# A change to a kernel

A Trainium2 kernel in raw Bass for eight cores. Each change is traced through the code before it is run; then its result is given, and at the end why.

## The inputs

From the reference program:

~~~python
D_MODEL = 1024
BATCH = 16
SEQ = 256
DEPTH = 2
DEC_BATCH = 4
DEC_SEQ = 2048
GRID_W = 64
N_DIR = 2
S5_WIDTH = D_MODEL // 2
S5_GROUP_CH = 16
S5_GROUPS = S5_WIDTH // S5_GROUP_CH
S5_STATE = 64
GLA_WIDTH = D_MODEL // 2
GLA_HEADS = 4
GLA_DV = GLA_WIDTH // GLA_HEADS
GLA_DK = GLA_DV // 2
GLA_KEY_WIDTH = GLA_HEADS * GLA_DK
GLA_GATE_RANK = 16
GLA_GATE_NORM = 16.0
GLA_CHUNK = 32
EPS = 1e-6
IN_WIDTHS = (S5_WIDTH, S5_WIDTH, GLA_KEY_WIDTH, GLA_KEY_WIDTH, GLA_WIDTH, GLA_WIDTH, GLA_GATE_RANK, D_MODEL, D_MODEL)
D_IN = sum(IN_WIDTHS)
def setup_inputs(seed: int = 0) -> dict:
    key = jax.random.key(seed)
    ks = jax.random.split(key, 32)
    nrm = lambda i, shape, s=1.0: s * jax.random.normal(ks[i], shape, jnp.float32)
    d = D_MODEL
    lam_im_base = math.pi * jnp.arange(S5_STATE, dtype=jnp.float32)
    return {
        'x_prompt': nrm(0, (BATCH, SEQ, d)),
        'x_sample': nrm(1, (DEC_BATCH, DEC_SEQ, d)),
        'c': nrm(2, (DEC_BATCH, d)),
        'state_s5_re': nrm(3, (DEC_BATCH, DEPTH, N_DIR, S5_GROUPS, S5_STATE), 0.3),
        'state_s5_im': nrm(4, (DEC_BATCH, DEPTH, N_DIR, S5_GROUPS, S5_STATE), 0.3),
        'state_gla': nrm(5, (DEC_BATCH, DEPTH, N_DIR, GLA_HEADS, GLA_DK, GLA_DV), 0.3),
        'c_ctx': nrm(6, (d,)),
        'norm_g': 1.0 + nrm(7, (DEPTH, d), 0.02),
        'w_mod': nrm(8, (DEPTH, d, 3 * d), d ** -0.5),
        'b_mod': nrm(9, (DEPTH, 3 * d), 0.02),
        'w_in': nrm(10, (DEPTH, d, D_IN), d ** -0.5),
        'gla_wg_up': nrm(11, (DEPTH, N_DIR, GLA_GATE_RANK, GLA_KEY_WIDTH), GLA_GATE_RANK ** -0.5),
        'gla_bg': nrm(12, (DEPTH, N_DIR, GLA_KEY_WIDTH), 0.1),
        'gla_norm_g': 1.0 + nrm(13, (DEPTH, GLA_WIDTH), 0.02),
        's5_lam_re': -0.5 + nrm(14, (DEPTH, N_DIR, S5_GROUPS, S5_STATE), 0.01),
        's5_lam_im': lam_im_base + nrm(15, (DEPTH, N_DIR, S5_GROUPS, S5_STATE), 0.01),
        's5_log_dt': jax.random.uniform(ks[16], (DEPTH, N_DIR, S5_GROUPS), jnp.float32,
                                        math.log(1e-3), math.log(1e-1)),
        's5_b_re': nrm(17, (DEPTH, S5_GROUPS, S5_STATE, S5_GROUP_CH), (2 * S5_GROUP_CH) ** -0.5),
        's5_b_im': nrm(18, (DEPTH, S5_GROUPS, S5_STATE, S5_GROUP_CH), (2 * S5_GROUP_CH) ** -0.5),
        's5_c_re': nrm(19, (DEPTH, S5_GROUPS, S5_GROUP_CH, S5_STATE), S5_STATE ** -0.5),
        's5_c_im': nrm(20, (DEPTH, S5_GROUPS, S5_GROUP_CH, S5_STATE), S5_STATE ** -0.5),
        's5_d': nrm(21, (DEPTH, S5_WIDTH)),
        'w_glu': nrm(22, (DEPTH, S5_WIDTH, S5_WIDTH), S5_WIDTH ** -0.5),
        'b_glu': nrm(23, (DEPTH, S5_WIDTH), 0.02),
        'w_pa': nrm(24, (DEPTH, S5_WIDTH, d), S5_WIDTH ** -0.5),
        'w_pb': nrm(25, (DEPTH, GLA_WIDTH, d), GLA_WIDTH ** -0.5),
        'w_o': nrm(26, (DEPTH, d, d), d ** -0.5),
        'final_norm_g': 1.0 + nrm(27, (d,), 0.02),
    }
~~~

## The kernel

This version passes the check below. Parts that the changes do not touch are left out, as marked.

~~~python
import math
import numpy as np
from contextlib import ExitStack
import concourse.bass as bass
import concourse.mybir as mybir
from concourse.bass_utils import run_bass_kernel_spmd
F32 = mybir.dt.float32
BF16 = mybir.dt.bfloat16
I32 = mybir.dt.int32
AF = mybir.ActivationFunctionType
ALU = mybir.AluOpType
AP = bass.AP
D = 1024
DIN = 4624
DEPTH = 2
NSEG = 8
T = NSEG * 256
NT = T // 128
NTT = T // 512
NR = T // 16
NK = 24
RING = 7
NROW = T // 64
NP = NROW + 64
MAGIC = 12582912.0
TWO_PI = 2.0 * math.pi
class Stream:
    def __init__(self, sem, name, step, known):
        self.sem, self.name, self.step, self.n = sem, name, step, 0
        self.known = known
        self.at = {}
    def inc(self, ins, *key):
        self.n += self.step
        self.at[key] = self.n
        ins.then_inc(self.sem, self.step)
        return ins
    def value(self, key):
        if key in self.at:
            return self.at[key]
        return self.known[self.name][key] if self.known is not None else 1
class Eng:
# ... lines 42 to 44 left out
    def wait_ge(self, st, *key):
        v = st.value(key)
        if self.seen.get(st.name, 0) < v:
            self.i.wait_ge(st.sem, v)
            self.seen[st.name] = v
    def on(self, ins, st, *key):
        v = st.value(key)
        if self.seen.get(st.name, 0) < v:
            ins._wait_ge(st.sem, v)
            self.seen[st.name] = v
        return ins
def build(known=None):
# ... lines 57 to 59 left out
    def stream(name, step=1):
        streams[name] = Stream(es.enter_context(nc.semaphore(name)), name, step, known)
        return streams[name]
    pe, act, dve, pool, sp = Eng(nc.tensor), Eng(nc.scalar), Eng(nc.vector), Eng(nc.gpsimd), Eng(nc.sync)
    def din(name, shape):
        return nc.dram_tensor(name, list(shape), F32, kind="ExternalInput")
    def dout(name, shape):
        return nc.dram_tensor(name, list(shape), F32, kind="ExternalOutput")
# ... lines 68 to 89 left out
    xs_d = nc.dram_tensor("xs_scr", [128, 8 * T], F32, kind="Internal")
    TB_Bt = [nc.dram_tensor("tb_bt%d" % l, [128, 16384], BF16, kind="Internal") for l in range(DEPTH)]
# ... lines 92 to 95 left out
    class Region:
        def __init__(self, start):
            self.top = start
        def __call__(self, name, cols, dt, parts=128):
            off = self.top
            self.top = off + (cols * size[dt] + 31) // 32 * 32
            return nc.alloc_sbuf_tensor_at(name, [parts, cols], dt, offset=off)
    def V(t, rowlen, off, dims, p0=0, np_=128):
        return AP(t, p0 * rowlen + off, [[rowlen, np_]] + [list(d) for d in dims])
# ... lines 105 to 107 left out
    WBF = [keep("wbf%d" % i, 2048, BF16) for i in range(RING)]
# ... lines 109 to 120 left out
    modv = keep("modv", 24, F32)
    gs = keep("gs", 8, F32)
    gate_l = keep("gate_l", 8, F32)
    fng = keep("fng", 8, F32)
# ... lines 125 to 127 left out
    vecs = [keep("vecs%d" % l, 44, F32) for l in range(DEPTH)]
    PH = keep.top
# ... lines 130 to 132 left out
    r = Region(PH)
    XT = [r("xt%d" % i, 8 * 512, F32) for i in range(2)]
    sq0 = r("sq0", 8 * 512, BF16)
    rstd0 = r("rstd0", 512, F32)
    rstmp0 = r("rstmp0", 512, F32)
# ... lines 138 to 142 left out
    pidx = r("pidx", 2 + NP, F32)
    freq = r("freq", 2, F32)
# ... lines 145 to 158 stand in the diff
            b = lambda n, c, dt: r(n + tag, c, dt)
            self.Tz = [b("Tz_m%d" % i, 3072, BF16) for i in range(2)]
# ... lines 161 to 164 left out
            self.Bc = b("Bc", 512, F32)
            self.Cc = b("Cc", 512, F32)
# ... lines 167 to 190 left out
    Bt = r("Bt", 16384, BF16)
# ... lines 192 to 214 left out
    nbg = r("nbg", 4, F32)
# ... lines 216 to 235 left out
    PS = [es.enter_context(nc.psum_tensor("ps%d" % i, [128, 512], F32)) for i in range(8)]
    PSB = [p.bitcast(BF16) for p in PS]
    def hTs(kt, t0, n):
        return hT[:, kt * T + t0: kt * T + t0 + n]
    s_const = stream("const")
# ... lines 241 to 247 stand in the diff
    s_pos = stream("pos")
    s_posa = stream("posa")
    s_xin = [stream("xin_%d" % i, 16) for i in range(2)]
    s_xadd = stream("xadd")
    s_xst = [stream("xst_%d" % i, 16) for i in range(2)]
    s_nsq = stream("nsq")
    s_nmm = stream("nmm")
    s_nrt = stream("nrt")
    s_nre = stream("nre")
    s_nx = stream("nx")
    s_hT = stream("hT_done")
# ... lines 259 to 266 left out
    s_tin = stream("tab_in", 16)
# ... lines 268 to 281 left out
    s_so = stream("s5_out", 16)
# ... lines 283 to 293 left out
    s_nbg = stream("nbg_v")
# ... lines 295 to 317 left out
    s_mm = stream("mg_mm")
    s_ma = stream("mg_a")
# ... lines 320 to 328 stand in the diff
    for b in range(12):
        wblk("mod", 0, b, w_mod_d, 8, b * 256, 256)
    for l in range(DEPTH):
# ... lines 332 to 343 left out
        for part, (wp, mcol) in enumerate(((w_pa_d, 2576), (w_pb_d, 3600))):
            for b in range(4):
                wblk("p%d" % part, l, b, wp, 4, b * 256, 256)
                wblk("m%d" % part, l, b, w_in_d, 8, mcol + b * 256, 256)
                if l + 1 < DEPTH:
                    k = part * 4 + b
                    for i in range(k * 12 // 8, (k + 1) * 12 // 8):
                        wblk("mod", l + 1, i, w_mod_d, 8, i * 256, 256)
        for b in range(4):
            wblk("wo", l, b, w_o_d, 8, b * 256, 256)
# ... lines 354 to 361 stand in the diff
        return w, kt, c0, n
    def w_view(name, l, i):
        w, kt, c0, n = w_shape(name, l, i)
        return WBF[ring[(name, l, i)] % RING][:, 0:kt * n].rearrange("p (k n) -> p k n", k=kt)
    def w_end(name, l, i):
        if name == "mod":
            return s_mod_mm, (l, i)
        if name == "u":
            return s_um, (l, 15)
        if name == "ga":
            return s_gam, (l, i * 2 + 1, NTT - 1)
        if name == "glu":
            return s_lm, (l, 3, NTT - 1)
        if name == "gl":
            return s_glm, (l, NTT - 1)
        if name in ("q", "k"):
            return s_qm, (l, i, name, NTT - 1)
        if name == "v":
# ... lines 380 to 385 stand in the diff
        while issued[0] <= order[(name, l, i)]:
# ... lines 387 to 404 stand in the diff
        if l == 1:
            pool.wait_ge(s_lgm, 0, 1, 1, NTT - 1)
        with nc.allow_non_contiguous_dma(reason="small"):
            s_wgu.inc(pool.i.dma_start(out=wgu.rearrange("r (d n) -> r d n", d=2), in_=wgu_d.ap()[l].rearrange("d r n -> r d n")), l)
    def pe_w(name, l, i):
        pe.wait_ge(s_win[ring[(name, l, i)] % RING], name, l, i)
        return w_view(name, l, i)
# ... lines 412 to 465 left out
        s_par.inc(s.dma_start(out=flags[:], in_=flags_d.ap()), "flags")
        s_par.inc(s.dma_start(out=condT[:], in_=cond_d.ap()), "cond")
        s_par.inc(s.dma_start(out=fng[:], in_=fng_d.ap()), "fng")
# ... lines 469 to 481 left out
    def sp_tab_in_store(l, b, i):
        jq, d, n = b // 2, b % 2, b * 2 + i
        sp.wait_ge(s_ta, l, "stg", b, i)
        dst = AP(TB_Bt[l], (jq * 4 + i * 2) * 1024 + d * 128, [[16384, 128], [256, 8], [1, 128]])
        s_tst[n % 2].inc(sp.i.dma_start(out=dst, in_=V(TAB[l].stg[n % 2], 1024, 0, [[128, 8], [1, 128]])), l, b, i)
    def sp_tab_gt_store(l, b):
        jq, d = b // 2, b % 2
        sp.wait_ge(s_tv, l, "GTc", b)
# ... lines 490 to 494 left out
    def tables_end(eng, l):
        for d in range(2):
            eng.wait_ge(s_tst[d], l, 7, d)
            eng.wait_ge(s_tgo[d], l, 6 + d)
            eng.wait_ge(s_tzo[d], l, 2 + d)
        eng.wait_ge(s_tao, l)
        eng.wait_ge(s_tp, l, "AA")
        eng.wait_ge(s_tm, l, "Z", 7, 1)
    def sp_x(tt):
        if tt >= 2:
            sp.wait_ge(s_hT, 0, tt - 2)
            sp.wait_ge(s_xst[tt % 2], tt - 2)
        src = V(x_d, 8 * T, tt * 512, [[T, 8], [1, 512]])
        s_xin[tt % 2].inc(sp.i.dma_start(out=V(XT[tt % 2], 4096, 0, [[512, 8], [1, 512]]), in_=src), tt)
    def sp_xs(tt):
        sp.wait_ge(s_xadd, tt)
        dst = V(xs_d, 8 * T, tt * 512, [[T, 8], [1, 512]])
        s_xst[tt % 2].inc(sp.i.dma_start(out=dst, in_=V(XT[tt % 2], 4096, 0, [[512, 8], [1, 512]])), tt)
    def sp_tables_in(l):
        s = sp.i
        tables_end(sp, l)
        if l == 0:
            sp.wait_ge(s_hT, 0, NTT - 1)
# ... lines 518 to 528 stand in the diff
    def sp_tables_in2(l):
        sp.wait_ge(s_xm, l, 15)
        for d in range(2):
            s_tin3.inc(sp.i.dma_start(out=GT[d][:], in_=TB_GT[l][d].ap()), l, 1 + d)
    def sp_s5_out(l):
        sp.wait_ge(s_cv, l, "end")
        s_so.inc(sp.i.dma_start(out=s5o_d.ap()[l], in_=E[1][:]), l)
# ... lines 536 to 543 left out
    def sp_gla_out(l, c, k, d):
        si = 2 * d + (k // 2) % 2
# ... lines 546 to 570 stand in the diff
        if b == 0 and l == 1:
            pe.wait_ge(s_lgv, 0, 1, 1, "KE")
            pe.wait_ge(s_ov, 0, 1, 1, NTT - 1)
        for oc in range(2):
            col = b * 2 + oc
            for kt in range(8):
# ... lines 577 to 588 stand in the diff
        pe.wait_ge(s_nsq, l, tt)
        for c in range(8):
            mm = pe.i.matmul(PS[bank][:], onesD[:], sq[:, c * 512:(c + 1) * 512], start=(c == 0), stop=(c == 7))
        s_nmm.inc(mm, l, tt)
    def act_norm_rt(l, tt, rs_tmp, rstd, bank):
        s_nrt.inc(act.on(act.i.activation(rs_tmp[:], PS[bank][:], AF.Ln, bias=eps_t[:, 0:1], scale=1.0), s_nmm, l, tt), l, tt)
        act.wait_ge(s_nrt, l, tt)
# ... lines 596 to 603 stand in the diff
        act.wait_ge(s_mod, l, "gs")
# ... lines 605 to 610 stand in the diff
    def dve_pos():
        dve.wait_ge(s_posa, "freq")
        for c in range(4):
            ins = dve.i.tensor_scalar(pang[:, c * NP:(c + 1) * NP], pidx[:, 2:2 + NP], freq[:, (c % 2):(c % 2) + 1],
                                      (c // 2) * (math.pi / 2), ALU.mult, ALU.add)
        s_pos.inc(ins, "ang")
# ... lines 617 to 620 left out
    def dve_range(st, key, t1, t2, ang):
        st.inc(dve.i.tensor_scalar(t1, ang, 1.0 / TWO_PI, MAGIC, ALU.mult, ALU.add), *key, 1)
        dve.wait_ge(st, *key, 1)
        st.inc(dve.i.tensor_scalar(t1, t1, -MAGIC, None, ALU.add), *key, 2)
        dve.wait_ge(st, *key, 2)
        st.inc(dve.i.scalar_tensor_tensor(t2, t1, -TWO_PI, ang, ALU.mult, ALU.add), *key, 3)
        dve.wait_ge(st, *key, 3)
        st.inc(dve.i.tensor_scalar(t2, t2, -math.pi, math.pi, ALU.max, ALU.min), *key)
    def dve_x(tt):
        xt = XT[tt % 2]
        dve.wait_ge(s_xin[tt % 2], tt)
        dve.wait_ge(s_pos, "pet")
        for h in range(2):
            xv = V(xt, 4096, h * 2048, [[512, 4], [64, 8], [1, 64]])
            if h == 0:
                pv = V(pet, 4 * NP, tt * 8, [[NP, 4], [1, 8], [0, 64]])
            else:
                pv = V(pet, 4 * NP, NROW, [[NP, 4], [0, 8], [1, 64]])
            ins = dve.i.tensor_tensor(xv, xv, pv, ALU.add)
        s_xadd.inc(ins, tt)
    def dve_tables(l):
# ... lines 642 to 650 left out
        for comp, dst in ((0, t.lrd), (1, t.th)):
            op(v.tensor_tensor(V(dst, 32, 0, [[16, 2], [1, 16]]), V(t.lam, 64, comp * 16, [[32, 2], [1, 16]]),
# ... lines 653 to 658 left out
            op(v.tensor_tensor(V(t.mag, W // 2, d * 384, [[NK, 16], [1, NK]]), V(t.lrd, 32, d * 16, [[1, 16], [0, NK]]), kb, ALU.mult), "mag", d)
# ... lines 660 to 672 stand in the diff
        half = [[16, 2], [1, 16]]
        w1, w2 = V(t.Ddg, 512, 0, half), V(t.Ddg, 512, 32, half)
        w3, den = V(t.Ddg, 512, 64, half), V(t.Ddg, 512, 96, half)
        op(v.tensor_scalar(w1, are, -1.0, None, ALU.add), "z1")
        op(v.tensor_tensor(den, lr, lr, ALU.mult), "z2")
        op(v.tensor_tensor(w2, li, li, ALU.mult), "z3")
        op(dve.on(v.tensor_tensor(den, den, w2, ALU.add), s_tv, l, "z3"), "z4")
# ... lines 680 to 682 left out
        op(dve.on(v.tensor_tensor(w2, w2, w3, ALU.add), s_tv, l, "z7"), "z8")
# ... lines 684 to 688 left out
        dve.wait_ge(s_tv, l, "zoh")
# ... lines 690 to 709 stand in the diff
            q = [[m, 4], [16, nk], [1, 16]]
# ... lines 711 to 717 stand in the diff
        def toeplitz(b, g2):
# ... lines 719 to 727 left out
            op(dve.on(v.tensor_tensor(tzv, V(t.Ddg, 512, 0, t128) if d == 0 else tzv, V(t.tz1, 512, 0, t128), ALU.add), s_tv, l, "tz1", b, g2), "tz", b, g2)
            dve.wait_ge(s_tv, l, "tz", b, g2)
        for b in range(9):
            for i in range(2):
                if b < 8:
                    d = b % 2
                    if b >= 2:
                        dve.wait_ge(s_tm, l, "Z", b - 2, 1)
                        if i == 1:
# ... lines 737 to 751 stand in the diff
            act.wait_ge(s_ov, 0, 1, 1, NTT - 1)
            act.wait_ge(s_om, 0, 1, 1, NTT - 1)
        s_ta.inc(act.on(act.i.activation(t.ldt[:], t.ldt[:], AF.Exp), s_par2[l], "all"), l, "dt")
        yield
# ... lines 756 to 758 left out
        yield
        yield
        for b in range(-1, 8):
            for i in range(2):
                if b >= 0:
                    jq, d, n = b // 2, b % 2, b * 2 + i
                    act.wait_ge(s_tm, l, "Bt", b, i)
                    if n >= 2:
                        act.wait_ge(s_tst[n % 2], l, (n - 2) // 2, i)
                    for comp in range(2):
                        ins = act.i.copy(V(t.stg[n % 2], 1024, comp * 64, [[256, 4], [128, 2], [1, 64]]), V(PSB[6], 1024, comp * 128, [[256, 4], [64, 2], [1, 64]]))
# ... lines 770 to 774 left out
    def pe_tables(l):
        t = TAB[l]
        for _ in range(3):
            yield
        for b in range(-1, 8):
            for i in range(2):
                if b >= 0:
                    d = b % 2
                    pe.wait_ge(s_tv, l, "BtT", b)
# ... lines 784 to 792 left out
                    pe.wait_ge(s_tv, l, "GTc", b)
                    pe.wait_ge(s_tv, l, "GTp", b)
# ... lines 795 to 807 left out
    def sp_tables(l):
        for _ in range(3):
            yield
        for b in range(-1, 8):
            for i in range(2):
# ... lines 813 to 818 left out
                yield
        sp_tab_tz_store(l, 3)
        sp.wait_ge(s_tp, l, "AA")
        s_tao.inc(sp.i.dma_start(out=TB_A[l].ap(), in_=TAB[l].AA[:]), l)
# ... lines 823 to 828 stand in the diff
    def pe_u(l):
        if l == 1:
# ... lines 831 to 837 stand in the diff
        wv = [pe_w("u", l, wb) for wb in range(2)]
        pe.wait_ge(s_hT, l, NTT - 1)
        for s in range(16):
            if s >= 8:
                pe.wait_ge(s_uea if s % 2 == 0 else s_uev, l, s - 8)
            for wb in range(2):
                for kt in range(8):
                    mm = pe.i.matmul(PS[s % 8][:, wb * 256:(wb + 1) * 256], V(hT, 8 * T, kt * T + s, [[16, 128]]), wv[wb][:, kt, :], start=(kt == 0), stop=(kt == 7))
# ... lines 846 to 854 left out
    def s5_space(eng, l):
# ... lines 856 to 862 stand in the diff
            tables_end(eng, 0)
            eng.wait_ge(s_tv, 0, "tz", 7, 1)
            eng.wait_ge(s_nx, 0, NTT - 1)
            for tt in range(NTT):
                eng.wait_ge(s_xst[tt % 2], tt)
            eng.wait_ge(s_hT, 0, NTT - 1)
# ... lines 869 to 880 left out
    def pe_x(l):
        pe.wait_ge(s_tin, l)
# ... lines 883 to 911 left out
    def dve_chain(l):
# ... lines 913 to 919 left out
        if l == 1:
            dve.wait_ge(s_so, 0)
# ... lines 922 to 961 left out
    def pe_ga(l):
        for q in range(16):
            oc, tt = q // 4, q % 4
            wv = pe_w("ga", l, oc // 2)
# ... lines 966 to 972 left out
    def act_ga(l, q):
        oc, tt = q // 4, q % 4
        act.wait_ge(s_gam, l, oc, tt)
# ... lines 976 to 1028 left out
    def pe_glu(l):
        wv = pe_w("glu", l, 0)
        pe.wait_ge(s_yte, l, 3, 1)
        for q in range(16):
            oc, tt = q // 4, q % 4
# ... lines 1034 to 1038 left out
    def act_glu(l):
        for q in range(16):
            oc, tt = q // 4, q % 4
            act.wait_ge(s_lm, l, oc, tt)
# ... lines 1043 to 1045 left out
    def dve_glu(l):
        for q in range(16):
            oc, tt = q // 4, q % 4
            o = oc * T + tt * 512
            sg_ = sgtA[q % 2]
            s_lv.inc(dve.on(dve.i.tensor_tensor(sg_[:], yT[:, o:o + 512], sg_[:], ALU.mult), s_la, l, oc, tt), l, "t", q)
            s_lv.inc(dve.on(dve.i.tensor_tensor(ya[:, o:o + 512], ya[:, o:o + 512], sg_[:], ALU.mult), s_lv, l, "t", q), l, oc, tt)
    def pe_gla_in(l):
        wv = pe_w("gl", l, 0)
        for tt in range(NTT):
            pe.wait_ge(s_la, l, 2 + tt // 4, tt % 4)
            for kt in range(8):
                mm = pe.i.matmul(PS[tt][0:16, :], wv[:, kt, :], hTs(kt, tt * 512, 512), start=(kt == 0), stop=(kt == 7))
            s_glm.inc(mm, l, tt)
    def act_gla_in(l):
        act.wait_ge(s_lv, l, 3, NTT - 1)
# ... lines 1062 to 1069 stand in the diff
            pe.wait_ge(s_oa, l, 0, 1, NTT - 1, "rt")
            pe.wait_ge(s_ov, l, 0, 1, NTT - 1)
        for which in ("q", "k"):
            wv = pe_w(which, l, c)
            for tt in range(NTT):
# ... lines 1075 to 1079 left out
                for kt in range(8):
                    mm = pe.i.matmul(PS[g][:], wv[:, kt, :], hTs(kt, tt * 512, 512), start=(kt == 0), stop=(kt == 7))
                s_qm.inc(mm, l, c, which, tt)
                g += 1
        wv = pe_w("v", l, c)
# ... lines 1085 to 1099 left out
        for tt in range(NTT):
            s_qe.inc(act.on(act.i.mul(QF[:, tt * 512:(tt + 1) * 512], PS[tt][:], 0.125), s_qm, l, c, "q", tt), l, c, "q", tt)
        for tt in range(NTT):
# ... lines 1103 to 1108 left out
        for tt in range(NTT):
# ... lines 1110 to 1124 left out
    def act_prep(l, c):
        a = act.i
        act.wait_ge(s_nbg, l)
# ... lines 1128 to 1136 left out
        for tt in range(NTT):
# ... lines 1138 to 1208 left out
                    s_sv.inc(dve.on(v.tensor_tensor(Tn[:], PS[b][:, 0:128], GEXT[d][:], ALU.add), s_gx[d], l, c), l, c, "T", k, d)
                else:
                    keep_ = EBF[d] if k % 2 == 0 else EBL[d]
                    s_sv.inc(dve.on(v.scalar_tensor_tensor(Tn[:], Tc[:], keep_[:, pv:pv + 1], PS[b][:, 0:128], ALU.mult, ALU.add), s_sv, l, c, "T", k - 1, d), l, c, "T", k, d)
# ... lines 1213 to 1256 left out
        for i, (h2, tt) in enumerate(items):
# ... lines 1258 to 1277 left out
        for i, (h2, tt) in enumerate(items):
# ... lines 1279 to 1300 left out
        for i, (h2, tt) in enumerate(items):
# ... lines 1302 to 1307 left out
    def pe_gb(l):
        pe.wait_ge(s_oa, l, 1, 1, NTT - 1, "rt")
        pe.wait_ge(s_ov, l, 1, 1, NTT - 1)
        for q in range(16):
            oc, tt = q // 4, q % 4
            wv = pe_w("gb", l, oc // 2)
# ... lines 1314 to 1319 left out
    def act_gb(l):
        for q in range(16):
            oc, tt = q // 4, q % 4
            act.wait_ge(s_gbm, l, oc, tt)
# ... lines 1324 to 1326 left out
    def dve_gb(l):
        for q in range(16):
            oc, tt = q // 4, q % 4
            o = oc * T + tt * 512
            s_gbv.inc(dve.on(dve.i.tensor_tensor(yb[:, o:o + 512], yb[:, o:o + 512], GBT[q % 2][:], ALU.mult), s_gba, l, oc, tt), l, oc, tt)
    MERGE = [(part, b, oc2, tt) for part in range(2) for b in range(4) for oc2 in range(2) for tt in range(NTT)]
# ... lines 1333 to 1335 left out
    def pe_merge(l):
        tab = pe_tables(1) if l == 0 else iter(())
        pe.wait_ge(s_gbv, l, 3, NTT - 1)
        pe.wait_ge(s_gba, l, 3, NTT - 1)
        for q, (part, b, oc2, tt) in enumerate(MERGE):
            wp, wm = pe_w("p%d" % part, l, b), pe_w("m%d" % part, l, b)
            if q >= 2:
                pe.wait_ge(s_mv, l, *MERGE[q - 2])
            src = ya if part == 0 else yb
            b1, b2 = PS[(q % 2) * 2], PS[(q % 2) * 2 + 1]
            for kt in range(8):
                pe.i.matmul(b1[:], wm[:, kt, oc2 * 128:(oc2 + 1) * 128], hTs(kt, tt * 512, 512), start=(kt == 0), stop=(kt == 7))
            for kt in range(4):
                mm = pe.i.matmul(b2[:], wp[:, kt, oc2 * 128:(oc2 + 1) * 128], src[:, kt * T + tt * 512: kt * T + (tt + 1) * 512], start=(kt == 0), stop=(kt == 3))
            s_mm.inc(mm, l, part, b, oc2, tt)
            if l == 0:
                if q % 3 == 0:
                    step(tab)
                if (oc2, tt) == (1, NTT - 1):
                    for i in mod_of(part, b):
                        pe_mod(1, i)
        drain(tab)
    def act_merge(l):
# ... lines 1359 to 1445 stand in the diff
        pool_wgu(0)
        pool_tables(0)
        for l in range(DEPTH):
# ... lines 1449 to 1452 left out
            pool_w("wo", l, 3)
    def prog_sp():
        sp_params()
# ... lines 1456 to 1465 stand in the diff
            tab = sp_tables(1) if l == 0 else iter(())
            sp_tables_in2(l)
            sp_s5_out(l)
            sp_gext(l, 0)
            for c in range(2):
                for k in range(1, NT, 2):
                    for d in range(2):
                        sp_gla_out(l, c, k, d)
                if c == 0:
# ... lines 1475 to 1489 stand in the diff
                for k in range(1, NT, 2):
                    for d in range(2):
# ... lines 1492 to 1504 stand in the diff
            pe_x(l)
            pe_ga(l)
# ... lines 1507 to 1517 left out
    def prog_act():
        act.wait_ge(s_const, "all")
        act.wait_ge(s_par, "all")
        s_scond.inc(act.i.activation(scond[:], condT[:], AF.Silu))
# ... lines 1522 to 1535 stand in the diff
            act_x(l)
            act_chain(l)
# ... lines 1538 to 1547 left out
            act_wo(l)
    def prog_dve():
# ... lines 1550 to 1564 stand in the diff
            dve_x_ev(l)
            dve_chain(l)
# ... lines 1567 to 1583 left out
def make_core_inputs(inputs, core):
# ... lines 1585 to 1606 left out
    if is_sample:
        for comp, key in enumerate(("state_s5_re", "state_s5_im")):
            st = np.asarray(inputs[key][b], f)
            st = st.reshape(DEPTH, 2, 16, 2, 64)
            st = st.transpose(0, 3, 4, 1, 2).reshape(DEPTH, 128, 2, 16)
# ... lines 1612 to 1665 left out
~~~

## The check

Each version is built for the chip and then run in the instruction-level simulator with its race detector on. The run must end, and the outputs must be finite and agree with the reference within bounds. A version can fail by a data race, a semaphore race, a deadlock, NaN or inf, wrong values, a read of memory that it has not written, or a refusal by the build. The simulator fills memory that was never written with NaN and refuses most reads of bytes that still belong to an earlier tile. The race detector takes semaphore waits and drains, with what follows from them, as order. Queue order serves between TensorE's matmuls and transposes, except in the row-tile case below; on another engine it does not order a compute instruction's write after an earlier compute instruction's read, whatever the distance. It also counts as data races, when nothing orders them, two engines on one PSUM bank and 32-partition quadrant, reads included; two matmuls from different row tiles of one tiling mode into one bank and quadrant; and two Pool instructions in which different Q7 cores both read or both write the same 16 partitions, the cores being counted from each operand's start partition. A wait on an engine's compute instruction covers its earlier compute instructions. Most reads of SBUF or PSUM bytes last written under another tensor's name are refused, padding included.

## Change 1, to the kernel above

~~~diff
--- before.py
+++ after.py
@@ -145,14 +145,16 @@
     tab0_start = r.top
     r = Region(ya_r.top)
     mg = r("mg", 8 * T, BF16)
-    sg = r("sg", 512, F32)
+    SG = [r("sg%d" % i, 512, F32) for i in range(2)]
     tAb = r("tAb", 512, F32)
     tab1_start = r.top
-    wo = r("wo", 8192, BF16)
-    XO = [r("xo%d" % i, 8 * 512, F32) for i in range(2)]
+    XO = [None] + [r("xo%d" % i, 8 * 512, F32) for i in range(1, NTT)]
     sq1 = r("sq1", 8 * 512, BF16)
     rstd1 = r("rstd1", 512, F32)
     rstmp1 = r("rstmp1", 512, F32)
+    r = Region(PH)
+    XO[0] = r("xo0", 8 * 512, F32)
+    XN = r("xn", 8 * 512, F32)
     class Tab:
         def __init__(self, start, tag):
             r = Region(start)
@@ -241,7 +243,6 @@
     s_par = stream("par", 16)
     s_par2 = [stream("par2_%d" % l, 16) for l in range(DEPTH)]
     s_win = [stream("win_%d" % i, 16) for i in range(RING)]
-    s_wo = [stream("wo_in%d" % i, 16) for i in range(4)]
     s_scond = stream("scond")
     s_mod_mm = stream("mod_mm")
     s_mod = stream("mod")
@@ -320,9 +321,8 @@
     s_mv = stream("mg_v")
     s_wom = stream("wo_mm")
     s_wov = stream("wo_v")
-    s_xo = [stream("xo_in%d" % i, 16) for i in range(2)]
-    s_xos = [stream("xo_st%d" % i, 16) for i in range(2)]
-    s_fin = stream("fin_a")
+    s_xo = [stream("xo_in%d" % i, 16) for i in range(NTT)]
+    s_xos = [stream("xo_st%d" % i, 16) for i in range(NTT)]
     blocks = []
     def wblk(name, l, i, w, kt, c0, n):
         blocks.append((name, l, i, w, kt, c0, n))
@@ -354,8 +354,7 @@
     order = {(n, l, i): wi for wi, (n, l, i, *_) in enumerate(blocks)}
     ring = {}
     for key in order:
-        if key[0] != "wo":
-            ring[key] = len(ring)
+        ring[key] = len(ring)
     ring_key = {v: k for k, v in ring.items()}
     def w_shape(name, l, i):
         _, _, _, w, kt, c0, n = blocks[order[(name, l, i)]]
@@ -380,6 +379,8 @@
             return s_qm, (l, i, "v", NT - 1)
         if name == "gb":
             return s_gbm, (l, i * 2 + 1, NTT - 1)
+        if name == "wo":
+            return s_wom, (l, NTT - 1, i * 2 + 1)
         return s_mm, (l, int(name[1]), i, 1, NTT - 1)
     issued = [0]
     def pool_w(name, l, i):
@@ -387,18 +388,11 @@
             nm, ll, ii, w, kt, c0, n = blocks[issued[0]]
             issued[0] += 1
             src = w.ap()[ll][:, c0:c0 + n].rearrange("(k p) n -> p k n", p=128)
-            if nm == "wo":
-                if ii == 0:
-                    pool.wait_ge(s_mm, ll, 1, 3, 1, NTT - 1)
-                    if ll == 0:
-                        tables_end(pool, 1)
-                dst, st = V(wo, 8192, ii * 256, [[1024, 8], [1, 256]]), s_wo[ii]
-            else:
-                rj = ring[(nm, ll, ii)]
-                if rj >= RING:
-                    used, key = w_end(*ring_key[rj - RING])
-                    pool.wait_ge(used, *key)
-                dst, st = WBF[rj % RING][:, 0:kt * n].rearrange("p (k n) -> p k n", k=kt), s_win[rj % RING]
+            rj = ring[(nm, ll, ii)]
+            if rj >= RING:
+                used, key = w_end(*ring_key[rj - RING])
+                pool.wait_ge(used, *key)
+            dst, st = WBF[rj % RING][:, 0:kt * n].rearrange("p (k n) -> p k n", k=kt), s_win[rj % RING]
             with nc.allow_non_contiguous_dma(reason="weight block"):
                 st.inc(pool.i.dma_start(out=dst, in_=src), nm, ll, ii)
     def pool_wgu(l):
@@ -518,11 +512,12 @@
             for tt in range(NTT):
                 sp.wait_ge(s_xst[tt % 2], tt)
         else:
+            sp.wait_ge(s_wom, 0, NTT - 1, 7)
             sp.wait_ge(s_hT, 1, NTT - 1)
-            sp.wait_ge(s_wom, 0, NTT - 1, 7)
+        s_tin.inc(s.dma_start(out=Bt[:], in_=TB_Bt[l].ap()), l)
+        if l == 1:
             for tt in range(NTT):
-                sp.wait_ge(s_xos[tt % 2], 0, tt)
-        s_tin.inc(s.dma_start(out=Bt[:], in_=TB_Bt[l].ap()), l)
+                sp.wait_ge(s_xos[tt], 0, tt)
         s_tin2.inc(s.dma_start(out=AAs[:], in_=TB_A[l].ap()), l, 0)
         s_tin2.inc(s.dma_start(out=EX[:], in_=s5ext_d.ap()[l]), l)
         s_tin3.inc(s.dma_start(out=Tz[:], in_=TB_Tz[l].ap()), l, 0)
@@ -546,25 +541,28 @@
         sp.wait_ge(s_gp, l, c, k, d)
         s_so2[si].inc(sp.i.dma_start(out=glao_d.ap()[l, k // 2, d, c], in_=SX[si][:]), l, c, k, d)
     def sp_xo(l, tt):
-        if tt >= 2:
-            sp.wait_ge(s_xos[tt % 2], l, tt - 2)
-            if l == 0:
-                sp.wait_ge(s_hT, 1, tt - 2)
-        elif l == 0:
-            sp.wait_ge(s_xst[tt], NTT - 2 + tt)
-            tables_end(sp, 1)
+        if l == 0:
+            if tt == 0:
+                for q in range(NTT):
+                    sp.wait_ge(s_xst[q % 2], q)
+            else:
+                tables_end(sp, 1)
+        else:
+            sp.wait_ge(s_xos[tt], 0, tt)
+        if tt == 0:
+            sp.wait_ge(s_mm, l, 0, 3, 1, NTT - 1)
         else:
             sp.wait_ge(s_mm, l, 1, 0, 0, 0)
         src = V(xs_d, 8 * T, tt * 512, [[T, 8], [1, 512]])
-        s_xo[tt % 2].inc(sp.i.dma_start(out=V(XO[tt % 2], 4096, 0, [[512, 8], [1, 512]]), in_=src), l, tt)
+        s_xo[tt].inc(sp.i.dma_start(out=V(XO[tt], 4096, 0, [[512, 8], [1, 512]]), in_=src), l, tt)
     def sp_xos(l, tt):
         last = l == DEPTH - 1
         if last:
-            sp.wait_ge(s_fin, l, tt)
+            sp.wait_ge(s_nx, l + 1, tt)
         else:
             sp.wait_ge(s_wov, l, tt, 7)
         dst = V(y_d if last else xs_d, 8 * T, tt * 512, [[T, 8], [1, 512]])
-        s_xos[tt % 2].inc(sp.i.dma_start(out=dst, in_=V(XO[tt % 2], 4096, 0, [[512, 8], [1, 512]])), l, tt)
+        s_xos[tt].inc(sp.i.dma_start(out=dst, in_=V(XO[tt], 4096, 0, [[512, 8], [1, 512]])), l, tt)
     def pe_mod(l, b):
         wv = pe_w("mod", l, b)
         pe.wait_ge(s_scond)
@@ -577,12 +575,14 @@
                 mm = pe.i.matmul(PS[7][:, col:col + 1], wv[:, kt, oc * 128:(oc + 1) * 128], scond[:, kt:kt + 1], start=(kt == 0), stop=(kt == 7))
         s_mod_mm.inc(mm, l, b)
     def dve_mod(l):
-        dve.wait_ge(s_mod_mm, l, 11)
+        dve.wait_ge(s_mod_mm, l, 7 if l == 0 else 11)
         dve.wait_ge(s_par, "all")
         if l == 1:
             dve.wait_ge(s_hT, 0, NTT - 1)
-        s_mod.inc(dve.i.tensor_tensor(modv[:], PS[7][:, 0:24], vecs[l][:, 0:24], ALU.add), l, "mod")
+        s_mod.inc(dve.i.tensor_tensor(modv[:, 0:16], PS[7][:, 0:16], vecs[l][:, 0:16], ALU.add), l, "mod")
         s_mod.inc(dve.on(dve.i.scalar_tensor_tensor(gs[:], modv[:, 8:16], 1.0, vecs[l][:, 24:32], ALU.add, ALU.mult), s_mod, l, "mod"), l, "gs")
+    def dve_mod_gate(l):
+        s_mod.inc(dve.on(dve.i.tensor_tensor(modv[:, 16:24], PS[7][:, 16:24], vecs[l][:, 16:24], ALU.add), s_mod_mm, l, 11), l, "gate")
     def act_norm_sq(l, tt, xt, sq):
         s_nsq.inc(act.i.activation(sq[:], xt[:], AF.Square), l, tt)
     def pe_norm(l, tt, sq, bank):
@@ -596,8 +596,8 @@
         if tt >= 1:
             act.wait_ge(s_nx, l, tt - 1)
         s_nre.inc(act.i.activation(rstd[:], rs_tmp[:], AF.Exp, scale=-0.5), l, tt)
-    def dve_norm(l, tt, xt, rstd):
-        s_nx.inc(dve.on(dve.i.tensor_tensor(V(xt, 4096, 0, [[512, 8], [1, 512]]), V(xt, 4096, 0, [[512, 8], [1, 512]]),
+    def dve_norm(l, tt, xt, rstd, out):
+        s_nx.inc(dve.on(dve.i.tensor_tensor(V(out, 4096, 0, [[512, 8], [1, 512]]), V(xt, 4096, 0, [[512, 8], [1, 512]]),
                                      V(rstd, 512, 0, [[0, 8], [1, 512]]), ALU.mult), s_nre, l, tt), l, tt)
     def act_norm_out(l, tt, xt):
         act.wait_ge(s_nx, l, tt)
@@ -605,6 +605,8 @@
         for c in range(8):
             ins = act.i.activation(hTs(c, tt * 512, 512), xt[:, c * 512:(c + 1) * 512], AF.Identity, bias=modv[:, c:c + 1], scale=gs[:, c:c + 1])
         s_hT.inc(ins, l, tt)
+    FRONT = [("x", 0), ("x", 1), ("S", 2), ("pm", 0), ("n", 0), ("n", 1), ("S", 4), ("mod", 0), ("h", 0), ("h", 1), ("S", 3), ("x", 2), ("x", 3), ("S", 1),
+             ("n", 2), ("n", 3), ("h", 2), ("h", 3), ("S", 20), ("gate", 0)]
     def act_pos():
         s_posa.inc(act.on(act.i.activation(freq[:], pidx[:, 0:2], AF.Exp, scale=-math.log(10000.0) / 256.0), s_const, "pidx"), "freq")
         s_posa.inc(act.on(act.i.activation(pet[:], pt2[:], AF.Sin), s_pos, "rr"), "sin")
@@ -660,13 +662,13 @@
         op(dve.on(v.tensor_scalar(V(t.ang, W, 384, [[768, 2], [1, 384]]), V(t.ang, W, 0, [[768, 2], [1, 384]]), math.pi / 2, None, ALU.add), s_tv, l, "mag", 1), "ang2")
         dve.wait_ge(s_tv, l, "ang2")
         dve_range(s_tv, (l, "rr"), t.tA[:], t.tB[:], t.ang[:])
-        yield
+        yield "slot"
         dve.wait_ge(s_ta, l, "sc")
         for comp in range(2):
             op(v.tensor_tensor(V(t.apw, W, comp * 384, [[768, 2], [1, 384]]), V(t.sc, W, (1 - comp) * 384, [[768, 2], [1, 384]]),
                                V(t.mag, W // 2, 0, [[384, 2], [1, 384]]), ALU.mult), "apw" if comp else "apw0")
         dve.wait_ge(s_tv, l, "apw")
-        yield
+        yield "slot"
         two = [[32, 2], [1, 16]]
         lr, li = V(t.lam, 64, 0, two), V(t.lam, 64, 16, two)
         are, aim = V(t.apw, W, 8, [[768, 2], [NK, 16]]), V(t.apw, W, 384 + 8, [[768, 2], [NK, 16]])
@@ -690,20 +692,24 @@
         def cmul(key, o_re, o_im, a_re, a_im, b_re, b_im, q1, q2, neg):
             op(v.tensor_tensor(q1, a_re, b_re, ALU.mult), *key, 1)
             op(v.tensor_tensor(q2, a_im, b_im, ALU.mult), *key, 2)
+            yield
             op(dve.on(v.tensor_tensor(o_re, q1, q2, ALU.subtract), s_tv, l, *key, 2), *key, 3)
             op(dve.on(v.tensor_tensor(q1, a_re, b_im, ALU.mult), s_tv, l, *key, 3), *key, 4)
+            yield
             op(v.tensor_tensor(q2, a_im, b_re, ALU.mult), *key, 5)
             if neg:
                 op(dve.on(v.scalar_tensor_tensor(o_im, q1, -1.0, q2, ALU.mult, ALU.subtract), s_tv, l, *key, 5), *key)
             else:
                 op(dve.on(v.tensor_tensor(o_im, q1, q2, ALU.add), s_tv, l, *key, 5), *key)
             dve.wait_ge(s_tv, l, *key)
+            yield
         for d in range(2):
             sq16 = [[16, 16], [1, 16]]
-            cmul(("bbar", d), V(t.bbar, 1024, d * 512, sq16), V(t.bbar, 1024, d * 512 + 256, sq16),
+            for _ in cmul(("bbar", d), V(t.bbar, 1024, d * 512, sq16), V(t.bbar, 1024, d * 512 + 256, sq16),
                  V(t.zoh, 64, d * 32, [[1, 16], [0, 16]]), V(t.zoh, 64, d * 32 + 16, [[1, 16], [0, 16]]),
-                 V(t.Bc, 512, 0, sq16), V(t.Bc, 512, 256, sq16), V(t.p1, 1024, 0, sq16), V(t.p2, 1024, 0, sq16), False)
-        yield
+                 V(t.Bc, 512, 0, sq16), V(t.Bc, 512, 256, sq16), V(t.p1, 1024, 0, sq16), V(t.p2, 1024, 0, sq16), False):
+                pass
+        yield "slot"
         def table(name, b, dst, nk, k0, ks, src, srl, soff, neg):
             jq, d = b // 2, b % 2
             m = nk * 16
@@ -711,7 +717,7 @@
             a = [[NK, 4], [ks, nk], [0, 16]]
             c = [[16, 4], [0, nk], [1, 16]]
             o = [[2 * m, 4], [16, nk], [1, 16]]
-            cmul((name, b), V(dst, 8 * m, 0, o), V(dst, 8 * m, m, o),
+            yield from cmul((name, b), V(dst, 8 * m, 0, o), V(dst, 8 * m, m, o),
                  V(t.apw, W, d * 768 + jq * 4 * NK + 7 + k0, a), V(t.apw, W, d * 768 + 384 + jq * 4 * NK + 7 + k0, a),
                  V(src, srl, soff + jq * 64, c), V(src, srl, soff + 256 + jq * 64, c),
                  V(t.p1, 1024, 0, q), V(t.p2, 1024, 0, q), neg)
@@ -737,15 +743,15 @@
                             dve.wait_ge(s_tgo[d], l, b - 2)
                     if i == 0:
                         k0, ks = (15, -1) if d == 0 else (0, 1)
-                        table("BtT", b, t.BtT[d], 16, k0, ks, t.bbar, 1024, d * 512, False)
+                        yield from table("BtT", b, t.BtT[d], 16, k0, ks, t.bbar, 1024, d * 512, False)
+                        k0, ks = (-7, 1) if d == 0 else (0, -1)
+                        yield from table("GTp", b, t.GTp[d], 8, k0, ks, t.Cc, 512, 0, True)
                     else:
                         k0, ks = (1, 1) if d == 0 else (16, -1)
-                        table("GTc", b, t.GTc[d], 16, k0, ks, t.Cc, 512, 0, True)
-                        k0, ks = (-7, 1) if d == 0 else (0, -1)
-                        table("GTp", b, t.GTp[d], 8, k0, ks, t.Cc, 512, 0, True)
+                        yield from table("GTc", b, t.GTc[d], 16, k0, ks, t.Cc, 512, 0, True)
                 if b >= 1:
                     toeplitz(b - 1, i)
-                yield
+                yield "slot"
     def act_tables(l):
         t = TAB[l]
         if l == 1:
@@ -823,6 +829,10 @@
     def step(gen, n=1):
         for _ in range(n):
             next(gen, None)
+    def slots(gen, n=1):
+        for _ in range(n):
+            while next(gen, "slot") != "slot":
+                pass
     def drain(gen):
         for _ in gen:
             pass
@@ -831,7 +841,7 @@
             pe.wait_ge(s_nrt, 1, NTT - 1)
             pe.wait_ge(s_wov, 0, NTT - 1, 7)
         else:
-            pe.wait_ge(s_mod, 0, "gs")
+            pe.wait_ge(s_mod, 0, "gate")
             pe.wait_ge(s_tv, 0, "tz", 7, 1)
             pe.wait_ge(s_ta, 0, "off", 7, 1)
             pe.wait_ge(s_nrt, 0, NTT - 1)
@@ -856,7 +866,7 @@
         if l == 1:
             eng.wait_ge(s_wom, 0, NTT - 1, 7)
             for tt in range(NTT):
-                eng.wait_ge(s_xos[tt % 2], 0, tt)
+                eng.wait_ge(s_xos[tt], 0, tt)
             eng.wait_ge(s_nx, 1, NTT - 1)
             eng.wait_ge(s_hT, 1, NTT - 1)
         else:
@@ -1062,8 +1072,7 @@
         for tt in range(NTT):
             s_gle.inc(act.on(act.i.copy(GL[0:16, tt * 512:(tt + 1) * 512], PS[tt][0:16, :]), s_glm, l, tt), l, tt)
     def dve_gla_in(l):
-        dve.wait_ge(s_so, l)
-        s_nbg.inc(dve.i.tensor_scalar(nbg[:], vecs[l][:, 36:40], -1.0, None, ALU.mult), l)
+        s_nbg.inc(dve.on(dve.i.tensor_scalar(nbg[:], vecs[l][:, 36:40], -1.0, None, ALU.mult), s_so, l), l)
     def pe_qkv(l, c):
         g = 0
         if c == 1:
@@ -1359,87 +1368,90 @@
         tab = act_tables(1) if l == 0 else iter(())
         for q, (part, b, oc2, tt) in enumerate(MERGE):
             act.wait_ge(s_mm, l, part, b, oc2, tt)
-            if q >= 1:
-                act.wait_ge(s_mv, l, *MERGE[q - 1])
-            s_ma.inc(act.i.activation(sg[:], PS[(q % 2) * 2][:], AF.Sigmoid), l, part, b, oc2, tt)
+            if q >= 2:
+                act.wait_ge(s_mv, l, *MERGE[q - 2])
+            s_ma.inc(act.i.activation(SG[q % 2][:], PS[(q % 2) * 2][:], AF.Sigmoid), l, part, b, oc2, tt)
             if l == 0:
                 if q % 3 == 0:
                     step(tab)
         drain(tab)
     def dve_merge(l):
         tab = dve_tables(1) if l == 0 else iter(())
-        if l == 0:
-            dve.wait_ge(s_hT, 0, NTT - 1)
-        s_mv.inc(dve.i.tensor_copy(gate_l[:], modv[:, 16:24]), l, "gate")
+        s_mv.inc(dve.on(dve.i.tensor_copy(gate_l[:], modv[:, 16:24]), s_mod, l, "gate"), l, "gate")
         dve.wait_ge(s_mv, l, "gate")
         for q, (part, b, oc2, tt) in enumerate(MERGE):
             ps2 = PS[(q % 2) * 2 + 1]
             o = (b * 2 + oc2) * T + tt * 512
-            dve.wait_ge(s_ma, l, part, b, oc2, tt)
             if part == 0:
-                s_mv.inc(dve.i.tensor_tensor(mg[:, o:o + 512], sg[:], ps2[:], ALU.mult), l, part, b, oc2, tt)
+                s_mv.inc(dve.on(dve.i.tensor_tensor(mg[:, o:o + 512], SG[q % 2][:], ps2[:], ALU.mult), s_ma, l, part, b, oc2, tt), l, part, b, oc2, tt)
             else:
                 if q > 32:
                     dve.wait_ge(s_mv, l, "add", q - 1)
-                s_mv.inc(dve.i.tensor_tensor(tAb[:], sg[:], ps2[:], ALU.mult), l, part, b, oc2, tt)
+                s_mv.inc(dve.on(dve.i.tensor_tensor(tAb[:], SG[q % 2][:], ps2[:], ALU.mult), s_ma, l, part, b, oc2, tt), l, part, b, oc2, tt)
                 s_mv.inc(dve.on(dve.i.tensor_tensor(mg[:, o:o + 512], mg[:, o:o + 512], tAb[:], ALU.add), s_mv, l, part, b, oc2, tt), l, "add", q)
-            if l == 0 and q % 3 == 0:
-                step(tab)
+            if l == 0:
+                if q % 3 == 0:
+                    whole = False
+                for _ in range(3 if q % 3 < 2 else 20):
+                    if not whole:
+                        whole = next(tab, "slot") == "slot"
         drain(tab)
         if l == 0:
             dve_mod(1)
+            dve_mod_gate(1)
     def pe_wo(l):
         if l == 0:
             pe.wait_ge(s_tv, 1, "tz", 7, 1)
             pe.wait_ge(s_ta, 1, "off", 7, 1)
+        wv = [pe_w("wo", l, b) for b in range(4)]
         for tt in range(NTT + 1):
             if tt < NTT:
                 for oc in range(8):
                     q = tt * 8 + oc
-                    pe.wait_ge(s_wo[oc // 2], "wo", l, oc // 2)
                     if q >= 6:
                         pe.wait_ge(s_wov, l, (q - 6) // 8, (q - 6) % 8)
                     else:
                         pe.wait_ge(s_mv, l, "add", 63)
                     for kt in range(8):
-                        mm = pe.i.matmul(PS[q % 6][:], wo[:, kt * 1024 + oc * 128: kt * 1024 + (oc + 1) * 128], mg[:, kt * T + tt * 512: kt * T + (tt + 1) * 512], start=(kt == 0), stop=(kt == 7))
+                        mm = pe.i.matmul(PS[q % 6][:], wv[oc // 2][:, kt, (oc % 2) * 128:(oc % 2 + 1) * 128], mg[:, kt * T + tt * 512: kt * T + (tt + 1) * 512], start=(kt == 0), stop=(kt == 7))
                     s_wom.inc(mm, l, tt, oc)
             if tt >= 1:
                 if tt >= 3:
                     pe.wait_ge(s_nrt, l + 1, tt - 3)
                 elif l == 0:
-                    pe.wait_ge(s_mod, 1, "mod")
+                    pe.wait_ge(s_mod, 1, "gate")
                 pe_norm(l + 1, tt - 1, sq1, 6 + (tt - 1) % 2)
     def dve_wo(l):
         for tt in range(NTT + 1):
             if tt < NTT:
-                xo = XO[tt % 2]
-                dve.wait_ge(s_xo[tt % 2], l, tt)
+                xo = XO[tt]
+                dve.wait_ge(s_xo[tt], l, tt)
                 for oc in range(8):
                     q = tt * 8 + oc
-                    dve.wait_ge(s_wom, l, tt, oc)
                     xs = xo[:, oc * 512:(oc + 1) * 512]
-                    s_wov.inc(dve.i.scalar_tensor_tensor(xs, PS[q % 6][:], gate_l[:, oc:oc + 1], xs, ALU.mult, ALU.add), l, tt, oc)
+                    s_wov.inc(dve.on(dve.i.scalar_tensor_tensor(xs, PS[q % 6][:], gate_l[:, oc:oc + 1], xs, ALU.mult, ALU.add), s_wom, l, tt, oc), l, tt, oc)
             if tt >= 1:
-                if l == 0:
-                    dve.wait_ge(s_xos[(tt - 1) % 2], l, tt - 1)
-                dve_norm(l + 1, tt - 1, XO[(tt - 1) % 2], rstd1)
+                if l < DEPTH - 1:
+                    if tt >= 2:
+                        dve.wait_ge(s_hT, l + 1, tt - 2)
+                    dve_norm(l + 1, tt - 1, XO[tt - 1], rstd1, XN)
+                else:
+                    dve.wait_ge(s_nre, l + 1, tt - 1)
+                    for c in range(8):
+                        xs = XO[tt - 1][:, c * 512:(c + 1) * 512]
+                        ins = dve.i.scalar_tensor_tensor(xs, xs, fng[:, c:c + 1], rstd1[:], ALU.mult, ALU.mult)
+                    s_nx.inc(ins, l + 1, tt - 1)
     def act_wo(l):
         for tt in range(NTT):
-            xo = XO[tt % 2]
             act.wait_ge(s_wov, l, tt, 7)
             if tt >= 1:
                 act.wait_ge(s_nmm, l + 1, tt - 1)
-            act_norm_sq(l + 1, tt, xo, sq1)
+            elif l == 0:
+                tables_end(act, 1)
+            act_norm_sq(l + 1, tt, XO[tt], sq1)
             act_norm_rt(l + 1, tt, rstmp1, rstd1, 6 + tt % 2)
             if l < DEPTH - 1:
-                act_norm_out(l + 1, tt, xo)
-            else:
-                act.wait_ge(s_nx, l + 1, tt)
-                for c in range(8):
-                    xs = xo[:, c * 512:(c + 1) * 512]
-                    ins = act.i.activation(xs, xs, AF.Copy, scale=fng[:, c:c + 1])
-                s_fin.inc(ins, l, tt)
+                act_norm_out(l + 1, tt, XN)
     def prog_pool():
         pool_consts()
         pool_w("mod", 0, 7)
@@ -1456,10 +1468,14 @@
         sp_x(0)
         sp_x(1)
         tab = sp_tables(0)
-        for tt in range(NTT):
-            sp_xs(tt)
-            if tt >= 1 and tt + 1 < NTT:
-                sp_x(tt + 1)
+        step(tab, 3)
+        for what, n in FRONT:
+            if what == "x":
+                sp_xs(n)
+            elif what == "h" and n + 2 < NTT:
+                sp_x(n + 2)
+            elif what == "S":
+                step(tab, n)
         drain(tab)
         for l in range(DEPTH):
             sp_tables_in(l)
@@ -1475,15 +1491,17 @@
                     sp_gext(l, 1)
             if l == 0:
                 sp_tab_params(1)
+                step(tab, 12)
+                sp_xo(l, 0)
                 drain(tab)
-            sp_xo(l, 0)
-            sp_xo(l, 1)
+            else:
+                sp_xo(l, 0)
+            for tt in range(1, NTT):
+                sp_xo(l, tt)
             for tt in range(NTT):
                 sp_xos(l, tt)
-                if tt + 2 < NTT:
-                    sp_xo(l, tt + 2)
         for tt in range(NTT):
-            sp.wait_ge(s_xos[tt % 2], DEPTH - 1, tt)
+            sp.wait_ge(s_xos[tt], DEPTH - 1, tt)
         for l in range(DEPTH):
             sp.wait_ge(s_so, l)
             for c in range(2):
@@ -1492,13 +1510,25 @@
                         sp.wait_ge(s_so2[2 * d + (k // 2) % 2], l, c, k, d)
     def prog_pe():
         pe.wait_ge(s_const, "all")
-        for b in range(12):
-            pe_mod(0, b)
         tab = pe_tables(0)
-        for tt in range(NTT):
-            if tt >= 2:
-                pe.wait_ge(s_nrt, 0, tt - 2)
-            pe_norm(0, tt, sq0, 2 + tt % 2)
+        step(tab, 3)
+        for what, n in FRONT:
+            if what == "pm":
+                for b in range(4):
+                    pe_mod(0, b)
+            elif what == "mod":
+                for b in range(4, 8):
+                    pe_mod(0, b)
+            elif what == "gate":
+                pe.wait_ge(s_mod, 0, "gs")
+                for b in range(8, 12):
+                    pe_mod(0, b)
+            elif what == "n":
+                if n >= 2:
+                    pe.wait_ge(s_nrt, 0, n - 2)
+                pe_norm(0, n, sq0, 2 + n % 2)
+            elif what == "S":
+                step(tab, n)
         drain(tab)
         for l in range(DEPTH):
             pe_u(l)
@@ -1522,14 +1552,17 @@
         act_pos()
         tab = act_tables(0)
         step(tab, 3)
-        for tt in range(NTT):
-            xt = XT[tt % 2]
-            act.wait_ge(s_xadd, tt)
-            if tt >= 1:
-                act.wait_ge(s_nmm, 0, tt - 1)
-            act_norm_sq(0, tt, xt, sq0)
-            act_norm_rt(0, tt, rstmp0, rstd0, 2 + tt % 2)
-            act_norm_out(0, tt, xt)
+        for what, n in FRONT:
+            if what == "n":
+                act.wait_ge(s_xadd, n)
+                if n >= 1:
+                    act.wait_ge(s_nmm, 0, n - 1)
+                act_norm_sq(0, n, XT[n % 2], sq0)
+                act_norm_rt(0, n, rstmp0, rstd0, 2 + n % 2)
+            elif what == "h":
+                act_norm_out(0, n, XT[n % 2])
+            elif what == "S":
+                step(tab, n)
         drain(tab)
         for l in range(DEPTH):
             act_u(l)
@@ -1550,15 +1583,19 @@
         dve.wait_ge(s_const, "all")
         dve_pos()
         tab = dve_tables(0)
-        step(tab, 3)
-        dve_x(0)
-        dve_x(1)
-        dve_mod(0)
-        for tt in range(NTT):
-            dve.wait_ge(s_xst[tt % 2], tt)
-            dve_norm(0, tt, XT[tt % 2], rstd0)
-            if tt + 2 < NTT:
-                dve_x(tt + 2)
+        slots(tab, 3)
+        for what, n in FRONT:
+            if what == "x":
+                dve_x(n)
+            elif what == "mod":
+                dve_mod(0)
+            elif what == "gate":
+                dve_mod_gate(0)
+            elif what == "n":
+                dve.wait_ge(s_xst[n % 2], n)
+                dve_norm(0, n, XT[n % 2], rstd0, XT[n % 2])
+            elif what == "S":
+                slots(tab, n)
         drain(tab)
         for l in range(DEPTH):
             dve_u(l)
~~~

### Trace

1. Hunks in diff order.
- Layout: `sg` becomes `SG[2]`. `wo` is dropped. `XO[1..3]` start at `tab1_start`, while `XO[0]` and `XN` sit at `PH`.
- Streams: `s_wo` and `s_fin` go; `s_xo` and `s_xos` become four each.
- `wo` blocks join the ring of 7; `w_end` and `pool_w` follow.
- `sp_tables_in`: for l=1 the `Bt` load precedes the `s_xos` waits.
- `sp_xo`/`sp_xos`: new waits, one slot per tt.
- `dve_mod` is split: columns 0:16, then `dve_mod_gate` for 16:24 (bank 7).
- `dve_norm` gains `out`; a `FRONT` schedule is added.
- `cmul` and `table` become generators; `GTp` moves to i==0; `slots` is added.
- `pe_u` waits "gate"; `s5_space` indexes `s_xos[tt]`; the `nbg` wait moves onto its instruction.
- Merge: double `SG`. `wo` phase: `XN` output for l=0, DVE scaling for the last layer.
- The SP, PE, ACT and DVE programs follow `FRONT`.

2. Space. `mg` is 32768 B, `SG` 4096, `tAb` 2048. The old tail held wo 16384 + 2×16384 = 49152 B; the new holds 3×16384 = 49152 B. `tab1_start` moves up 2048 B. The total cannot be formed from the printed lines, and the growth is small.

3. What shares bytes with `XO[0]` and `XN`? `XT[0]` and `XT[1]` lie at `PH`, 16384 B each, an exact match. The definition of `ya_r` is left out. `ya` and `yb` are 4·T bf16 = 16384 B each, so 32 KiB below `ya_r.top` fits `ya` under `XO[0]` and `yb` under `XN`. The wait `s_mm, l, 0, 3, 1, NTT - 1` in `sp_xo` fits this: it is q=31, the last read of `ya`. The l=0 load also waits for every `s_xst`, and SP met `s_hT(0,3)` earlier. The first `XN` write follows `s_wom(0,0,0)`, which covers all the merge's PE reads of `yb`.

4. Does the `Bt` load at l=1 overwrite `XO[0]` during its store? It waits `s_wom(0,3,7)` and `s_hT(1,3)`, but no `s_xos`. `Bt` is 32768 B, the size of `mg`; its region start is left out. `GT` is loaded after `s_xm(l,15)`, when `Bt` is dead, and is still needed while `ya` fills, which suggests that the area begins above `ya`. If it begins at `ya_r.top`, `Bt` covers `mg` alone and `s_wom` suffices. If it begins at `PH`, no semaphore wait orders the load after `XO[0]`'s store. The point stays open.

5. `XO[1]` now lies where `wo` was, and `wo` waited for the end of the merge. Is `s_mm(l,1,0,0,0)` enough? In layer 0, `TAB[1]` occupies that start during the merge, so no merge operand can live there. `tables_end(sp, 1)` holds the l=0 loads until the tables end. The l=1 load also waits for `s_xos[tt]` of layer 0. `tables_end(act, 1)` guards `sq1`. Closed.

6. Ring. The last layer-0 blocks run p1b2, m1b2, mod9, p1b3, m1b3, mod10, mod11, wo0..wo3. wo0 reuses p1b2's slot and wo3 p1b3's, each gated by its `s_mm`. Block wo i is last read at tt=3, oc=2i+1, exactly the key `w_end` returns. `pe_wo` takes all four views first, and none needs a later PE instruction. No cycle.

7. Merge. At q=2 ACT writes `SG[0]` after `s_mv` q=0, DVE's read of it. PE refills banks 0 and 1 for q=2 after the same event, which follows `s_ma` q=0. At q=3 the other pair behaves alike; q=63 waits for 61. `tAb` retains `"add", q - 1`. Closed.

8. DVE generator pacing. Slots 0–2 are the preliminaries; a body (b,i) is slot 3+2b+i. An i=0 body with two tables has six plain yields and its "slot", and 3+3+20 calls per three q suffice. PE body (b,i) is step 5+2b+i at q=3·step, because its range starts at -1. DVE (2,0), slot 7, begins at q=21 and needs Z(0,1), PE step 6 at q=18. toeplitz(1,0) in that slot needs PE step 7, at q=21 after `s_mm` 21. PE does not need `s_mv` 22 for that. No cycle.

9. `GTp` earlier: may PE still read the buffer of b-2? `dve.wait_ge(s_tm, l, "Z", b - 2, 1)` stands above the `if i == 1`, so it also runs for i==0. `p1` and `p2` are protected by the final wait inside `cmul`, which the yields do not remove.

10. SP reaches `sp_xo(0,0)`, with its wait for q=31, after 12 steps, through body (3,0). Could q=31 need a later store? Before `s_mm` 31, PE runs 11 steps, up to body (2,1), and DVE and ACT are at comparable slots; the stores those need belong to earlier bodies already issued. After q=31 SP drains. Some store bodies are left out; the printed counts show no cycle.

11. Front. ACT n1 needs `s_nx(0,0)`, which DVE gives in n0 after `s_xst`. SP reaches `sp_x(2)` at h0, after `s_hT(0,0)` and `s_xst(0)`. Both `XT` slots therefore hold x0/x1 until h0/h1, then x2/x3. S4 precedes "mod" on DVE, PE, ACT and SP alike. Pool's block 7 waits `mod_mm(0,0)`, which PE issues after two b=-1 bodies; their contents are left out, but the printed b>=0 guards put the main work later. Blocks 8..11 are needed only at the end.

12. Bank 7 in the front: DVE reads 0:16 after block 7's matmuls; PE waits `s_mod(0,"gs")` before writing 16:24, and DVE reads these after block 11. `pe_u(0)` waits "gate". By the Trainium skill's PSUM page, engines must be kept apart by bank and quadrant; these waits do so. The zero region's clear leaves finished columns' data intact. For l=1, `pe_norm` waits "gate" before it uses bank 7.

13. `modv[16:24]` is copied to `gate_l` after "gate", and DVE waits `s_mv` "gate" before gate(1) overwrites it. The 0:16 overwrite waits `s_hT(0,3)`. Rewriting `gate_l` in layer 1 follows `s_nre(1,3)`, which ACT gives after `s_wov(0,3,7)`.

14. wo phase, l=0. DVE at tt=1 writes `XN` from `XO[0]` on `s_nre(1,0)`; that implies the `s_wov` ACT waited on, so the DVE read-after-write has a semaphore. At tt=2 it waits `s_hT(1,0)` before reusing `XN`; at tt=4 it waits `s_hT(1,2)`. ACT rewrites `rstd1` only after `s_nx` of tt-1. The store and the norm both only read `XO`.

15. Last layer. DVE waits `s_nre(2,tt-1)`, then eight fp32 SBUF ops scale `XO` in place by `fng[:, c:c+1]` and `rstd1`; the operands are legal. `fng` arrived under `s_par "all"`, waited in `dve_mod(0)`. ACT's Square read precedes `s_nre`. `sp_xos` waits `s_nx(2,tt)`, attached to the last op. The product equals norm times `fng`. PE at tt=3 waits only `s_nrt(2,0)`, so the pipeline moves.

16. Weighing. No printed line fails. The riskiest new access is the early `Bt` load; `sp.wait_ge(s_wom, 0, NTT - 1, 7)` closes it if `Bt` covers `mg` alone. A data race there is the chief remaining way to fail, then a front deadlock through unprinted table bodies. The forecast is a pass.

Verdict before the run: it passes the check (chance of passing: 77 in 100).

### Result

The version passed the check. It also gave the right result on a Trainium2 chip.

## Why change 1 passed

A near version failed with a data race:

~~~text
PsumBankConflict: PSUM bank conflict (core 0): DVE READ(ps7) and the earlier PE WRITE(ps7) both use PSUM bank 7, partitions 0-31, and nothing orders them: the earlier instruction is PE instruction #4128 and engine DVE is only synchronized with PE instructions through #4096.
Prior Instruction I-9262 :  PE Matmult out=[dt.float32@ps7_set+23:[[512, 128], [1, 1]]] in=[dt.bfloat16@scond_62_set+7:[[8, 128], [1, 1]], dt.bfloat16@wbf4_48_set+1920:[[2048, 128], [1, 128]]] start_tensor_calc=False stop_tensor_calc=True tile_size=(128, 128) tile_position=(0, 0)  update:S[mod_mm]++1
[cut]
~~~

From that version to this one:

~~~diff
--- before.py
+++ after.py
@@ -576,5 +576,5 @@
         s_mod_mm.inc(mm, l, b)
     def dve_mod(l):
-        dve.wait_ge(s_mod_mm, l, 7)
+        dve.wait_ge(s_mod_mm, l, 7 if l == 0 else 11)
         dve.wait_ge(s_par, "all")
         if l == 1:
@@ -1447,4 +1447,6 @@
             if tt >= 1:
                 act.wait_ge(s_nmm, l + 1, tt - 1)
+            elif l == 0:
+                tables_end(act, 1)
             act_norm_sq(l + 1, tt, XO[tt], sq1)
             act_norm_rt(l + 1, tt, rstmp1, rstd1, 6 + tt % 2)
@@ -1519,4 +1521,5 @@
                     pe_mod(0, b)
             elif what == "gate":
+                pe.wait_ge(s_mod, 0, "gs")
                 for b in range(8, 12):
                     pe_mod(0, b)
~~~

The place most easily broken is bank 7 at the end of the layer-0 merge. The body of `mod_of` is left out; by the printed order of the weight blocks, `range(k * 12 // 8, (k + 1) * 12 // 8)`, the last merge block, k = 7, brings mod blocks 10 and 11. `pe_merge` issues them after the matmuls of q = 63, at 16 matmuls each. `dve_merge` then calls `dve_mod(1)`, which reads `PS[7][:, 0:16]`.

With `dve.wait_ge(s_mod_mm, l, 7)`, DVE is ordered after PE only as far as `s_mm` of q = 63, through ACT's `s_ma`. The message fits: the PE write is `ps7_set+23`, with `scond_62_set+7` and `wbf4_48_set+1920` (7·256 + 128, so kt 7, second half), which is the last matmul of block 11. It is #4128 and DVE is synchronized through #4096: 32 apart, the two blocks. The message does not name the layer, but layer 0 is excluded. There blocks 8 to 11, 64 matmuls, follow the block 7 that DVE waits for, so the gap would be at least 64. PE also reaches them only after `s_nsq` of tile 2, which needs the `s_xadd` that DVE gives after its read.

The columns differ (23 against 0 to 15), but the rule goes by bank and quadrant. The message and the Trainium skill's PSUM page both state it, and the page says such overlap raises a collision error on trn2. `7 if l == 0 else 11` makes DVE wait for block 11 before the read. The other two added waits, `tables_end(act, 1)` and `pe.wait_ge(s_mod, 0, "gs")`, do not order this pair. The earlier kernel waited for `l, 11` in both layers. The near version on a chip: not run.

The trace in hindsight. Step 12 decided the right bank but closed layer 0 only. For layer 1 it cites the "gate" wait, which stands in `pe_wo` before `pe_norm`, and never the `11` in `dve_mod`, which keeps the merge's last blocks off the DVE read.

Step 15 is false in "PE at tt=3 waits only `s_nrt(2,0)`": PE also waits `s_wov` before the matmuls and `s_nsq(2,2)` in `pe_norm`. The pipeline still moves.

Steps 3, 4, 8, 10 and 11 rest partly on left-out layout or table bodies. The pass settles, in the simulator, step 4's doubt over the early `Bt` load and the deadlock doubts of steps 10 and 11.

To carry over. When a DVE read of a PSUM bank is narrowed to some columns and its wait is lowered to match, check for every layer or caller which later matmuls still write that bank and quadrant, since disjoint columns give no protection.
